# A change to a kernel

A Trainium2 kernel in Tile. Each change is traced through the code before it is run; then its result is given, and at the end why.

## The inputs

From the reference program:

~~~python
D_MODEL = 1024
BATCH = 1
SEQ = 128
DEPTH = 2
DEC_BATCH = 1
DEC_SEQ = 256
PAST_LEN = 128
GRID_W = 64
MLA_HEADS = 6
MLA_NOPE = 64
MLA_ROPE = 32
MLA_QK = MLA_NOPE + MLA_ROPE
MLA_V = 64
Q_LORA = 256
KV_LORA = 128
NA_HEADS = 6
NA_HD = 64
NA_KR = 8
NA_KW = 16
DF_HEADS = 4
DF_HD = 64
DF_QK = 32
MLA_W = MLA_HEADS * MLA_V
NA_W = NA_HEADS * NA_HD
DF_W = DF_HEADS * DF_HD
MIX_W = MLA_W + NA_W + DF_W
SPLIT_SIZES = (Q_LORA, KV_LORA, MLA_ROPE, NA_W, NA_W, NA_W, DF_W, DF_W, DF_W)
IN_COLS = Q_LORA + KV_LORA + MLA_ROPE + 3 * NA_W + 3 * DF_W
D_FF = -(-8 * D_MODEL // (3 * 256)) * 256
ROPE_BASE = 10000.0
EPS = 1e-6
Q_BLOCK = 128
NEG = -1e30
kernel_name = 'hybrid_mla_natten_diff_dit_step'
~~~

The reference program's inputs, by name, type and shape:

~~~text
x_prompt: float32 [1, 128, 1024]
x_sample: float32 [1, 256, 1024]
cache_mla_ckv: float32 [1, 2, 128, 128]
cache_mla_krope: float32 [1, 2, 128, 32]
cache_na_k: float32 [1, 2, 6, 128, 64]
cache_na_v: float32 [1, 2, 6, 128, 64]
cache_df_k: float32 [1, 2, 4, 128, 64]
cache_df_v: float32 [1, 2, 4, 128, 64]
c: float32 [1, 1024]
c_ctx: float32 [1024]
w_mod: float32 [2, 1024, 6144]
b_mod: float32 [2, 6144]
g_mix: float32 [2, 1024]
w_in: float32 [2, 1024, 2336]
g_qa: float32 [2, 256]
w_uq: float32 [2, 256, 576]
g_kva: float32 [2, 128]
w_ukv: float32 [2, 128, 768]
g_mla_q: float32 [2, 96]
g_mla_k: float32 [2, 96]
g_na_q: float32 [2, 64]
g_na_k: float32 [2, 64]
na_rpb: float32 [2, 6, 15, 31]
g_df_q: float32 [2, 32]
g_df_k: float32 [2, 32]
df_lq1: float32 [2, 32]
df_lk1: float32 [2, 32]
df_lq2: float32 [2, 32]
df_lk2: float32 [2, 32]
g_df_sub: float32 [2, 64]
w_out: float32 [2, 1024, 1024]
g_ffn: float32 [2, 1024]
w_gate: float32 [2, 1024, 2816]
w_up: float32 [2, 1024, 2816]
w_down: float32 [2, 2816, 1024]
~~~

## The kernel

This version passes the check below. Parts that the changes do not touch are left out, as marked.

~~~python
import math
from contextlib import ExitStack
import numpy as np
import concourse.bass as bass
import concourse.tile as tile
from concourse import mybir
from concourse._compat import with_exitstack
F32 = mybir.dt.float32
F32R = mybir.dt.float32r
AF = mybir.ActivationFunctionType
ALU = mybir.AluOpType
AX = mybir.AxisListType
P = 128
DM = 1024
KD = DM // P
NT = 384
NL = 256
# ... lines 18 to 23 left out
GRID_W = 64
CHUNKS = ((0, 416), (416, 384), (800, 384), (1184, 384), (1568, 512), (2080, 256))
PC_BMOD, PC_GMIX, PC_GFFN, PC_GQA, PC_GKVA, PC_NAQ, PC_NAK, PC_SUB, PC_MQ, PC_MK, PC_W = (
    0, 48, 56, 64, 66, 67, 68, 69, 70, 71, 72)
PR_MQ, PR_MK, PR_NAK, PR_DQ, PR_DK, PR_KVA, PR_L, PR_W = 0, 96, 192, 256, 288, 320, 448, 576
CA_CKV, CA_KR, CA_NAK, CA_NAV, CA_DFK, CA_DFV, CA_W = 0, 128, 160, 544, 928, 1184, 1440
KEY0 = {"P": 0, 0: 128, 1: 256, 2: 384}
@with_exitstack
def trunk(ctx: ExitStack, tc, xT_d, cv_d, pcol_d, prow_d, cache_d, dfk_d, rope_d, bias_d, ident_d,
          w_mod, w_in, w_uq, w_ukv, w_out, w_gate, w_up, w_down, yT_d, new_d):
    nc = tc.nc
    PSUM = bass.MemoryType.PSUM
    cst = ctx.enter_context(tc.tile_pool(name="cst", bufs=1))
    act = ctx.enter_context(tc.tile_pool(name="act", bufs=1))
    par = ctx.enter_context(tc.tile_pool(name="par", bufs=1))
    raw = ctx.enter_context(tc.tile_pool(name="raw", bufs=3))
    wsp = ctx.enter_context(tc.tile_pool(name="wsp", bufs=3))
    sm = ctx.enter_context(tc.tile_pool(name="sm", bufs=4))
    ps_m = ctx.enter_context(tc.tile_pool(name="ps_m", bufs=1, space=PSUM))
    cnt = [0]
    def nm(s):
        cnt[0] += 1
        return f"{s}_{cnt[0]}"
    def bank(pool, tag):
        return pool.tile([P, 512], F32, tag=tag, name=nm(tag))
    pools = {}
    def phase(name, **tags):
        if "es" in pools:
            pools["es"].close()
            pools.clear()
        pools["es"] = e = ExitStack()
        for t, n in tags.items():
            pools[t] = e.enter_context(tc.tile_pool(name=f"ps_{name}_{t}", bufs=n, space=PSUM))
    def acc(tag="a"):
        return bank(pools[tag], tag)
    def small(n):
        return sm.tile([P, 16], F32, tag="small", name=nm("small"), bufs=32)[:, :n]
    def tps():
        return bank(pools["t"], "t")
# ... lines 63 to 74 left out
    ident = cst.tile([P, P], F32, name="ident")
# ... lines 76 to 80 left out
    def load(src, shape):
        r = raw.tile([P, 2048], F32, tag="raw", name=nm("raw"))
        n = 1
        for s in shape:
            n *= s
        v = r[:, :n]
        if len(shape) == 2:
            v = v.rearrange("p (a b) -> p a b", a=shape[0])
        nc.sync.dma_start(v, src)
        return v
    def split(src, shape):
        a, b = shape
        hi = wsp.tile([P, 1024], F32R, tag="wh", name=nm("wh"))[:, :a * b].rearrange("p (a b) -> p a b", a=a)
        lo = wsp.tile([P, 1024], F32R, tag="wl", name=nm("wl"))[:, :a * b].rearrange("p (a b) -> p a b", a=a)
        nc.scalar.activation(hi, src, AF.Copy)
        nc.vector.tensor_tensor(lo, src, hi.bitcast(F32), op=ALU.subtract)
        return hi, lo
    w_order, w_ready, w_next = [], {}, [0]
    raws = {}
    def w_raw(key, src, shape):
        if key not in raws:
            raws[key] = load(src, shape)
# ... lines 103 to 113 stand in the diff
                        for sub, ww in ((0, w),) if w is not None else ((0, w_gate), (1, w_up)):
                            w_order.append(((name, l, mb + m, sub), (name, l, mb, sub),
                                            ww[l, :, mb * P:(mb + 2) * P].rearrange("(k p) c -> p k c", p=P), [KD, 256],
                                            slice(0, KD), slice(m * P, (m + 1) * P), (KD, P)))
            for m in range(KD):
                for kb in range(0, KF, 11):
# ... lines 120 to 123 left out
    def w_get(*key, ahead=2):
        want = next(i for i, o in enumerate(w_order) if o[0] == key)
        while w_next[0] <= min(want + ahead, len(w_order) - 1):
            k, rk, src, rs, ks, cs, shape = w_order[w_next[0]]
            r = w_raw(rk, src, rs)
            w_ready[k] = split(r[:, ks, cs], shape)
            w_next[0] += 1
        return w_ready.pop(key)
    def mm3(out, sh, sl, mh, ml, first, last):
        nc.tensor.matmul(out, sh, mh, start=first, stop=False)
        nc.tensor.matmul(out, sh, ml, start=False, stop=False)
        nc.tensor.matmul(out, sl, mh, start=False, stop=last)
    mods = [cst.tile([P, 48, 2], F32, name=f"mod{l}") for l in range(DEPTH)]
    aff = [cst.tile([P, 2, KD, 2], F32, name=f"aff{l}") for l in range(DEPTH)]
# ... lines 138 to 149 stand in the diff
                for i in range(2):
                    nc.sync.dma_start(t[:, i], w_mod[l, kb * P:(kb + 2) * P, cols[2 * i]:cols[2 * i] + 512].rearrange("(k p) c -> p k c", p=P))
                ws = [[t[:, g // 2, k, (g % 2) * n:(g % 2) * n + n] for g in range(4)] for k in range(2)]
            for k in range(kn):
                for g in range(4):
                    nc.tensor.matmul(pm[32 * g:32 * g + 32, :n], sv[:, kb + k, :], ws[k][g],
                                     start=(kb + k == 0), stop=(kb + k == KD - 1), tile_position=(0, 32 * g))
            yield
        ev = sm.tile([P, 512], F32, tag="mev", name=nm("mev"), bufs=1)
        nc.scalar.activation(ev[:, :n], pm[:, :n], AF.Copy)
        nb = n // P
        pt = tps().rearrange("p (b r) -> p b r", r=P)
        for b in range(nb):
            nc.tensor.transpose(pt[:, b, :], ev[:, b * P:(b + 1) * P], ident)
        for g in range(4):
            c0 = cols[g] // P
            nc.vector.tensor_tensor(
# ... lines 167 to 174 stand in the diff
    def mod_steps(n):
        while n > 0 and mod_q:
            try:
                next(mod_q[0])
                n -= 1
            except StopIteration:
                mod_q.pop(0)
    def mod_until(gen):
        while gen in mod_q:
            mod_steps(1)
    def mod_aff(l, i, k0, k1):
        c0, g0 = (8, PC_GMIX) if i == 0 else (32, PC_GFFN)
        nc.vector.scalar_tensor_tensor(
            aff[l][:, i, k0:k1], mods[l][:, c0 + k0:c0 + k1, :], 1.0,
            pcol[l][:, g0 + k0:g0 + k1].unsqueeze(2).to_broadcast([P, k1 - k0, 2]), op0=ALU.add, op1=ALU.mult)
    STREAMS = ((0, NL, 0), (NL, NT, 1))
    def norm_add(st, k):
        sq = sm.tile([P, NT], F32, tag="row", name=nm("sq"), bufs=6)
        nc.scalar.activation(sq, xT[:, k, :], AF.Square)
        if k == 0:
            st["acc"] = sq
        elif k < KD - 1:
# ... lines 197 to 209 stand in the diff
        nc.gpsimd.tensor_tensor(rs, ms, mhalf[:, :3], op=ALU.pow)
# ... lines 211 to 219 stand in the diff
            nc.vector.tensor_tensor(t, xT[:, k, :], bc, op=ALU.mult)
            for a, b, v in STREAMS:
                nc.vector.tensor_scalar(t[:, a:b], t[:, a:b], aff[l][:, 0, k, v:v + 1],
                                        mods[l][:, k, v:v + 1], op0=ALU.mult, op1=ALU.add)
            nc.scalar.activation(hh[:, k, :], t, AF.Copy)
            nc.vector.tensor_tensor(hl[:, k, :], t, hh[:, k, :].bitcast(F32), op=ALU.subtract)
# ... lines 226 to 240 left out
    def bc3(ap, n):
        return ap.unsqueeze(2).to_broadcast([P, ap.shape[1], n])
    def bcm(ap, n):
        return ap.unsqueeze(1).to_broadcast([P, n, ap.shape[1]])
# ... lines 245 to 251 left out
        nc.vector.tensor_tensor(out, out, tmp, op=ALU.add)
    w_plan()
    for l in range(DEPTH):
        pc = pcol[l]
        phase(f"in{l}", z=4, u=2, t=1)
        if l == 0:
            nst = {}
# ... lines 259 to 275 stand in the diff
        wk = es.enter_context(tc.tile_pool(name=f"wk{l}", bufs=2))
        def tok(n=576, dt=F32):
            return wk.tile([P, 576], dt, tag="tok", name=nm("tok"), bufs=6)[:, :n]
        def heads(ap, h):
            return ap.rearrange("p (h d) -> p h d", h=h)
# ... lines 281 to 295 stand in the diff
            g = prow[:, off:off + 32]
            nc.vector.tensor_tensor(tb[:, :, 0, :], rope[:, :, 0, :], bcm(g, 2), op=ALU.mult)
            t5, r5 = (v[:, :, 1, :].rearrange("p t (h s e) -> p t h s e", h=2, s=2) for v in (tb, rope))
            g4 = g.rearrange("p (h s e) -> p h s e", h=2, s=2)
            for s in range(2):
                nc.vector.tensor_tensor(t5[:, :, :, s, :], r5[:, :, :, s, :],
# ... lines 302 to 304 left out
        lp = sm.tile([P, 2, 32], F32, tag="lp", name=nm("lp"), bufs=1)
        lq = prow[:, PR_L:PR_L + 128].rearrange("p (a b c) -> p a b c", a=2, b=2)
        nc.vector.tensor_tensor(lp, lq[:, :, 0, :], lq[:, :, 1, :], op=ALU.mult)
        ls = small(2)
        nc.vector.tensor_reduce(ls, lp, axis=AX.X, op=ALU.add)
        le = small(2)
# ... lines 311 to 316 stand in the diff
        def pump(n):
# ... lines 318 to 327 stand in the diff
                    for k in range(2):
                        mm3(z[t][:, :n], hh[:, kb + k, s], hl[:, kb + k, s], wh[:, k, :], wl[:, k, :],
# ... lines 330 to 336 stand in the diff
        mskr = ws.tile([P, 4], F32, name=f"mskr{l}")
        nc.vector.tensor_copy(ckT[:, 0:P], cache[:, CA_CKV:CA_CKV + P])
        mla = [units(3, 96) for _ in range(2)]
        vm = ws.tile([P, 4, 6, 64], F32, name=f"vm{l}")
        def key_rope(i, src, tab):
            junk = wk.tile([P, 8, 32], F32, tag="rt", name=nm("rt"), bufs=3)
# ... lines 343 to 350 left out
        def done_a(t, z):
            ms = small(2)
            junk = tok()
            nc.scalar.activation(junk[:, 0:256], z[:, 0:256], AF.Square, scale=1.0 / 16, accum_out=ms[:, 0:1])
            nc.scalar.activation(junk[:, 256:384], z[:, 256:384], AF.Square, scale=128.0 ** -0.5, accum_out=ms[:, 1:2])
            rs = small(2)
# ... lines 357 to 367 left out
            def transposes():
                pt = tps()
                for j in range(3):
                    nc.tensor.transpose(pt[:, j * P:(j + 1) * P], n[:, j * P:(j + 1) * P], ident)
                for j in range(2):
                    nc.scalar.activation(cqT[:, j, t * P:(t + 1) * P], pt[:, j * P:(j + 1) * P], AF.Copy,
                                         scale=pc[:, PC_GQA + j:PC_GQA + j + 1])
                nc.scalar.activation(ckT[:, KEY0[t]:KEY0[t] + P], pt[:, 256:384], AF.Copy, scale=pc[:, PC_GKVA:PC_GKVA + 1])
            todo.append(transposes)
        def heads_T(which, n, c0, col):
            def half(j):
                pt = tps()[:96, :NT].rearrange("p (h t) -> p h t", h=3)
                for h in range(3):
                    nc.tensor.transpose(pt[:, h, :], n[:, 3 * j + h, :], ident)
                nc.scalar.activation(mla[j][which][:, :, c0:c0 + P], pt, AF.Copy, scale=col[:96, :])
            todo.append(lambda: half(0))
            todo.append(lambda: half(1))
        def up_q(t):
            s = slice(t * P, (t + 1) * P)
            zz = []
            ms = small(6)
            for c in range(2):
                zq = acc("u")
                for k in range(2):
                    nc.tensor.matmul(zq[:, :288], cqT[:, k, s], wuq[:, k, c * 288:(c + 1) * 288], start=(k == 0), stop=(k == 1))
                junk = tok()
                nc.scalar.activation(junk[:, :288], zq[:, :288], AF.Square)
                nc.vector.tensor_reduce(ms[:, 3 * c:3 * c + 3], heads(junk[:, :288], 3), axis=AX.X, op=ALU.add)
                zz.append(zq)
# ... lines 397 to 412 stand in the diff
            zz = []
            ms = small(6)
            for c in range(2):
                zk = acc("u")
                nc.tensor.matmul(zk[:, :384], ckT[:, k0:k0 + P], wukv[:, c * 384:(c + 1) * 384], start=True, stop=True)
                zv = heads(zk[:, :384], 3)
                jv = heads(tok(192), 3)
                nc.scalar.activation(jv, zv[:, :, 0:64], AF.Square, scale=96.0 ** -0.5)
                nc.vector.tensor_reduce(ms[:, 3 * c:3 * c + 3], jv, axis=AX.X, op=ALU.add)
                nc.scalar.activation(vm[:, i, 3 * c:3 * c + 3, :], zv[:, :, 64:128], AF.Copy)
                zz.append(zv)
            rs = small(6)
            rsqrt(rs, ms, mskr[:, i:i + 1])
            n = heads(tok(), 6)
            for c in range(2):
# ... lines 428 to 440 stand in the diff
                nc.scalar.activation(junk, z[:, :384], AF.Square, scale=1.0 if which == 0 else 0.125)
                ms = small(6)
                nc.vector.tensor_reduce(ms, heads(junk, 6), axis=AX.X, op=ALU.add)
                rs = small(6)
                rsqrt(rs, ms, 64 * EPS if which == 0 else EPS)
                n = tok(384)
                nc.vector.tensor_tensor(heads(n, 6), heads(z[:, :384], 6), bc3(rs, 64), op=ALU.mult)
                if which == 1 and t == 2:
                    nk = tok(384)
                    nc.gpsimd.tensor_tensor(heads(nk, 6), heads(n, 6), bcm(prow[:, PR_NAK:PR_NAK + 64], 6), op=ALU.mult)
                    nc.gpsimd.dma_start(new_d[l, :, CA_NAK:CA_NAK + 384], nk)
                def transposes():
                    pt = tps()[:, :NT].rearrange("p (h t) -> p h t", h=3)
                    for j in range(3):
                        nc.tensor.transpose(pt[:, j, :], n[:, j * P:(j + 1) * P], ident)
                    if which == 0:
                        nc.scalar.activation(qTn[:, :, t * P:(t + 1) * P], pt, AF.Copy, scale=pc[:, PC_NAQ:PC_NAQ + 1])
                    else:
# ... lines 459 to 466 stand in the diff
                nc.gpsimd.dma_start(new_d[l, :, CA_NAV:CA_NAV + 384], vn[:, 3].rearrange("p h d -> p (h d)"))
        g1(3, done_nv, 2)
        dfo = []
        def done_d(t, z):
            if not dfo:
                pump(len(todo))
                dfo.append(ws.tile([P, 3, 16, 32], F32, tag="m2", name=nm("dfo")))
            junk = tok(512)
# ... lines 475 to 478 left out
            rs = small(16)
# ... lines 480 to 483 left out
            for i, (tb, off) in enumerate((("dq", PR_DQ), ("dk", PR_DK))):
                hs = slice(8 * i, 8 * i + 8)
                if t < 2:
                    tmp = wk.tile([P, 8, 32], F32, tag="rt", name=nm("rt"), bufs=3)
                    rot_into(dfo[0][:, t, hs, :], n[:, hs, :], 8, tabs[tb][:, t], tmp)
                else:
# ... lines 490 to 503 stand in the diff
        ol = act.tile([P, KD, NT], F32R, tag="hl", name=nm("ol"))
# ... lines 505 to 527 stand in the diff
            st = {}
            def lat(i, t):
                def s1():
                    if i == 0 and t == 0:
                        st["pT"] = [wk.tile([P, 3, NL], F32, tag="pT", name=nm("pT"), bufs=4) for _ in range(2)]
                        if biased:
                            st["bias"] = wk.tile([P, 2, 6, 64], F32, tag="bias", name=nm("bias"))
                            nc.sync.dma_start(st["bias"], bias_d[l, :, h0:h0 + 2])
                    ps = acc("s")[:, :NT]
                    nc.tensor.matmul(ps, qs[i][:, t * P:(t + 1) * P], ks[i][:, 0:NT], start=True, stop=True)
                    if biased:
# ... lines 539 to 547 stand in the diff
                return s1, s2, None
            def own():
                def s1():
                    maps = []
                    for i in range(2):
                        if biased or i == 0:
# ... lines 554 to 562 stand in the diff
                def s3():
                    po = acc("o")
                    for b in range(3):
                        for i in range(2):
                            nc.tensor.matmul(po[64 * i:64 * i + 64, 0:NL], v[:, b, h0 + i, :], st["pT"][i][:, b, :],
                                             start=(b == 0), stop=(b == 2), tile_position=(0, 64 * i))
# ... lines 569 to 579 left out
        def df_unit(h):
            qd, kd = dfu[h] = units(2, P, F32R)
# ... lines 582 to 584 left out
            nc.scalar.activation(kd[:, :, 0:P], kc, AF.Copy)
            nc.vector.tensor_tensor(kd[64:, :, 0:P], kc[64:], kd[64:, :, 0:P].bitcast(F32), op=ALU.subtract)
            def tile_T(t):
                src = dfo[0][:, t].rearrange("p (i a) d -> p i a d", i=2)[:, :, 2 * h:2 * h + 2, :]
                sts = []
                for i in range(2):
# ... lines 591 to 597 stand in the diff
                def second():
                    pt = tps().rearrange("p (i a t) -> p i a t", i=2, a=2)
                    for i in range(2):
                        for a in range(2):
                            w = sts[i][:, a, 1 - i:5 - i, :].rearrange("p s d -> p (s d)")
                            nc.tensor.matmul(pt[:, i, a, :], w, identr, start=True, stop=True)
# ... lines 604 to 613 left out
        def df_steps(h):
            st = {}
            def part(t):
                nk = NT if t < 2 else P
                nb = nk // P
                def s1():
                    qd, kd = dfu[h]
                    while ready[h]:
                        pump(1)
# ... lines 623 to 645 stand in the diff
                def s3():
# ... lines 647 to 656 stand in the diff
                    rsqrt(rs, ms, EPS)
                    if h % 2 == 0:
# ... lines 659 to 665 stand in the diff
                            kt = 6 + h // 2
                            nc.scalar.activation(oh[:, kt, :], pt, AF.Copy, scale=subg)
                            nc.vector.scalar_tensor_tensor(ol[:, kt, :], pt, subg, oh[:, kt, :].bitcast(F32),
                                                           op0=ALU.mult, op1=ALU.subtract)
                        todo.append(last)
# ... lines 671 to 673 left out
        def mla_pair(j):
            hs = [2 * j, 2 * j + 1]
# ... lines 676 to 679 left out
        at = {}
        for j in range(2):
            mla_pair(j)
        at[len(steps)] = 0
        mla_pair(2)
        at[len(steps)] = 1
        na_pair(0)
        df_steps(0)
        at[len(steps)] = 2
        na_pair(1)
        df_steps(1)
        at[len(steps)] = 3
# ... lines 692 to 698 stand in the diff
                df_unit(at[i])
            if i < len(steps):
                steps[i][0]()
            if 2 <= i < len(steps) + 2:
                steps[i - 2][1]()
# ... lines 704 to 727 stand in the diff
        sh2 = mods[l][:, 24:32, :]
        nc.scalar.activation(fh[:, :, NT:], sh2, AF.Copy)
        nc.vector.tensor_tensor(fl[:, :, NT:], sh2, fh[:, :, NT:].bitcast(F32), op=ALU.subtract)
# ... lines 731 to 736 stand in the diff
                wh, wl = w_get("gu", l, m, sub)
                po = acc()
# ... lines 739 to 761 stand in the diff
            for kb in (0, 6, 11, 17):
                wh, wl = w_get("down", l, m, kb)
                for k in range(6 if kb in (0, 11) else 5):
                    mm3(po[:, :NT], wh[:, k, :], wl[:, k, :], uh[:, kb + k, :], ul[:, kb + k, :],
                        kb + k == 0, kb + k == KF - 1)
# ... lines 767 to 780 stand in the diff
def _bias_index():
    p = np.arange(P)
    half, cq = p // GRID_W, p % GRID_W
    u = np.arange(6)
    ck = np.arange(GRID_W)
# ... lines 786 to 800 left out
def kernel(**inputs):
# ... lines 802 to 814 left out
    prow = np.concatenate([a["g_mla_q"], a["g_mla_k"], a["g_na_k"], a["g_df_q"], a["g_df_k"], a["g_kva"],
# ... lines 816 to 820 left out
    cache = np.concatenate([a["cache_mla_ckv"][0].transpose(0, 2, 1), a["cache_mla_krope"][0],
# ... lines 822 to 825 left out
    bias = rpb[:, :, _bias_index()].transpose(0, 2, 1, 3, 4)
# ... lines 827 to 838 left out
    for n, v in feeds.items():
        v = np.ascontiguousarray(v)
        arrays[f"in_{n}"] = v
        args.append(nc.dram_tensor(f"in_{n}", v.shape, mybir.dt.from_np(v.dtype), kind="ExternalInput").ap())
    for n, s in outs.items():
        args.append(nc.dram_tensor(f"out_{n}", s, F32, kind="ExternalOutput").ap())
# ... lines 845 to 856 left out
~~~

## The check

Each version is built for the chip and then run in the instruction-level simulator with its race detector on. The run must end, and the outputs must be finite and agree with the reference within bounds. A version can fail by a data race, a semaphore race, a deadlock, NaN or inf, wrong values, a read of memory that it has not written, or a refusal by the build. The simulator fills memory that was never written with NaN and refuses most reads of bytes that still belong to an earlier tile. Tile gives a tile its slot at its first write; tiles of one tag take their slots in the order in which the code first writes them, while other ready work may be reordered; a deadlock over slots is found when the kernel is built. The race detector takes semaphore waits and drains, with what follows from them, as order. Queue order serves between TensorE's matmuls and transposes, except in the row-tile case below; on another engine it does not order a compute instruction's write after an earlier compute instruction's read, whatever the distance. It also counts as data races, when nothing orders them, two engines on one PSUM bank and 32-partition quadrant, reads included; two matmuls from different row tiles of one tiling mode into one bank and quadrant; and two Pool instructions in which different Q7 cores both read or both write the same 16 partitions, the cores being counted from each operand's start partition. A wait on an engine's compute instruction covers its earlier compute instructions. Most reads of SBUF or PSUM bytes last written under another tensor's name are refused, padding included.

## Change 1, to the kernel above

~~~diff
--- before.py
+++ after.py
@@ -103,11 +103,13 @@
         return raws[key]
     def w_plan():
         for l in range(DEPTH):
-            for c0, n in CHUNKS:
-                for kb in range(0, KD, 2):
-                    w_order.append((("in", l, c0, kb), ("in", l, c0, kb // 4),
-                                    w_in[l, kb // 4 * 512:(kb // 4 + 1) * 512, c0:c0 + n].rearrange("(k p) c -> p k c", p=P), [4, n],
-                                    slice(kb % 4, kb % 4 + 2), slice(0, n), (2, n)))
+            blocks = [(c0, n, kb) for c0, n in CHUNKS for kb in range(0, KD, 2)]
+            if l == 0:
+                blocks[2:6] = blocks[4:6] + blocks[2:4]
+            for c0, n, kb in blocks:
+                w_order.append((("in", l, c0, kb), ("in", l, c0, kb // 4),
+                                w_in[l, kb // 4 * 512:(kb // 4 + 1) * 512, c0:c0 + n].rearrange("(k p) c -> p k c", p=P), [4, n],
+                                slice(kb % 4, kb % 4 + 2), slice(0, n), (2, n)))
             for name, w, nt in (("out", w_out, KD), ("gu", None, KF)):
                 for mb in range(0, nt, 2):
                     for m in range(2):
@@ -138,12 +140,12 @@
     pcol = [cst.tile([P, PC_W], F32, name=f"pcol{l}") for l in range(DEPTH)]
     for l in range(DEPTH):
         nc.gpsimd.dma_start(pcol[l], pcol_d[l])
-    def mod_set(l, cols, n):
+    def mod_set(l, cols, n, pre=()):
         pm = bank(ps_m, "m")
         kn = 512 // n
         for kb in range(0, KD, kn):
             if kn == 1:
-                w = load(w_mod[l, kb * P:(kb + 1) * P, cols[0]:cols[0] + 2048], [2048])
+                w = pre[kb] if kb < len(pre) else load(mod_rows(l, kb, cols[0]), [2048])
                 ws = [[w[:, g * n:(g + 1) * n] for g in range(4)]]
             else:
                 t = raw.tile([P, 2, 2, 512], F32, tag="raw", name=nm("raw"))
@@ -167,8 +169,10 @@
                 mods[l][:, c0:c0 + nb, :], pt[:, :nb, 32 * g:32 * g + 2],
                 pcol[l][:, PC_BMOD + c0:PC_BMOD + c0 + nb].unsqueeze(2).to_broadcast([P, nb, 2]), op=ALU.add)
     mod_q = []
-    def mod_full(l, q):
-        yield from mod_set(l, [q * 2048 + g * 512 for g in range(4)], 512)
+    def mod_rows(l, kb, c0):
+        return w_mod[l, kb * P:(kb + 1) * P, c0:c0 + 2048]
+    def mod_full(l, q, pre=()):
+        yield from mod_set(l, [q * 2048 + g * 512 for g in range(4)], 512, pre)
         if q != 1:
             mod_aff(l, q // 2, 0, KD)
         yield
@@ -197,13 +201,12 @@
             nc.vector.tensor_tensor(st["acc"], st["acc"], sq, op=ALU.add)
         else:
             st["last"] = sq
-    def norm_rstd(st, tag, fill=lambda n: None):
+    def norm_rstd(st, tag):
         pm = acc(tag)
         for i, sq in enumerate((st["acc"], st["last"])):
             for t in range(3):
                 nc.tensor.matmul(pm[:, t:t + 1], sq[:, t * P:(t + 1) * P], ones[:, 0:1],
                                  start=(i == 0 and t == 0), stop=(i == 1 and t == 2))
-            fill(1)
         ms = small(3)
         nc.vector.tensor_scalar(ms, pm[:, :3], 1.0 / DM, EPS, op0=ALU.mult, op1=ALU.add)
         rs = small(3)
@@ -211,9 +214,10 @@
         dg = sm.tile([P, 3, P], F32, tag="row", name=nm("dg"), bufs=6)
         for t in range(3):
             nc.vector.tensor_scalar(dg[:, t, :], ident, rs[:, t:t + 1], None, op0=ALU.mult)
+        yield
         bc = acc(tag)
         nc.tensor.matmul(bc[:, :NT], ones, dg, start=True, stop=True)
-        return bc[:, :NT]
+        yield bc[:, :NT]
     def norm_apply(l, bc, hh, hl, k0, k1):
         for k in range(k0, k1):
             t = sm.tile([P, NT], F32, tag="row", name=nm("nt"), bufs=6)
@@ -259,17 +263,29 @@
             for k in range(KD):
                 norm_add(nst, k)
             bc1s = sm.tile([P, NT], F32, tag="row", name="bc1s", bufs=6)
-            nc.scalar.activation(bc1s, norm_rstd(nst, "u"), AF.Copy)
+            nc.scalar.activation(bc1s, list(norm_rstd(nst, "u"))[1], AF.Copy)
             hh = act.tile([P, KD, NT], F32R, tag="hh", name=nm("hh"))
             hl = act.tile([P, KD, NT], F32R, tag="hl", name=nm("hl"))
+            z0 = {}
             for h in range(2):
                 for _ in mod_set(0, [h * 512, h * 512 + 256, 1024 + h * 512, 1024 + h * 512 + 256], 256):
                     pass
                 mod_aff(0, 0, 4 * h, 4 * h + 4)
                 norm_apply(0, bc1s, hh, hl, 4 * h, 4 * h + 4)
-            mod_gens = {}
+                if h == 0:
+                    for ci in range(2):
+                        c0, n = CHUNKS[ci]
+                        z0[ci] = [acc("z" if ci == 0 or t == 0 else "u") for t in range(3)]
+                        for kb in (0, 2):
+                            wh, wl = w_get("in", 0, c0, kb, ahead=1 if (ci, kb) < (1, 2) else 0)
+                            for t in range(3):
+                                for k in range(2):
+                                    s = slice(t * P, (t + 1) * P)
+                                    mm3(z0[ci][t][:, :n], hh[:, kb + k, s], hl[:, kb + k, s], wh[:, k, :], wl[:, k, :],
+                                        kb + k == 0, False)
+            mod_gens, early = {}, []
             for key in ((0, 1), (0, 2), (1, 0), (1, 1), (1, 2)):
-                mod_gens[key] = mod_full(*key)
+                mod_gens[key] = mod_full(*key, pre=early if key == (1, 1) else ())
                 mod_q.append(mod_gens[key])
         es = ExitStack()
         ws = es.enter_context(tc.tile_pool(name=f"ws{l}", bufs=1))
@@ -281,15 +297,16 @@
         def units(h, dims, dt=F32):
             return (ws.tile([P, 3, NT], dt, tag="qu", name=nm("qu"), bufs=3)[:dims, :h, :],
                     ws.tile([P, 3, 512], dt, tag="ku", name=nm("ku"), bufs=3)[:dims, :h, :])
+        dma = nc.sync if l == 0 else nc.gpsimd
         cache = ws.tile([P, 160], F32, name=f"cache{l}")
-        nc.gpsimd.dma_start(cache, cache_d[l, :, 0:160])
+        dma.dma_start(cache, cache_d[l, :, 0:160])
         prow = par.tile([P, PR_W], F32, tag="prow", name=nm("prow"))
         nc.gpsimd.dma_start(prow, prow_d[l:l + 1, :].to_broadcast([P, PR_W]))
         wuq = ws.tile([P, 2, 576], F32, tag="m1", name=nm("wuq"))
-        nc.gpsimd.dma_start(wuq, w_uq[l].rearrange("(k p) c -> p k c", p=P))
+        dma.dma_start(wuq, w_uq[l].rearrange("(k p) c -> p k c", p=P))
         m2 = ws.tile([P, 1536], F32, tag="m2", name=nm("m2"))
         wukv = m2[:, 768:]
-        nc.gpsimd.dma_start(wukv, w_ukv[l])
+        dma.dma_start(wukv, w_ukv[l])
         tabs = {}
         for name, off in (("mq", PR_MQ + 64), ("mk", PR_MK + 64), ("dq", PR_DQ), ("dk", PR_DK)):
             tb = par.tile([P, 2, 2, 32], F32, tag="tab" + name, name=nm("tab"))
@@ -311,6 +328,8 @@
         nc.scalar.activation(le, ls, AF.Exp)
         lam = par.tile([P, 1], F32, tag="lam", name=nm("lam"))
         nc.vector.tensor_scalar(lam, le[:, 0:1], le[:, 1:2], lam_init, op0=ALU.subtract, op1=ALU.add)
+        nlam = par.tile([P, 1], F32, tag="nlam", name=nm("nlam"))
+        nc.vector.tensor_scalar(nlam, lam, -1.0, None, op0=ALU.mult)
         subg = par.tile([P, 1], F32, tag="subg", name=nm("subg"))
         nc.vector.tensor_scalar(subg, pc[:, PC_SUB:PC_SUB + 1], 1.0 - lam_init, None, op0=ALU.mult)
         todo = []
@@ -318,10 +337,12 @@
             for _ in range(n):
                 if todo:
                     todo.pop(0)()
-        def g1(ci, done, n_pump):
+        slot = [0]
+        def g1(ci, done, every):
             c0, n = CHUNKS[ci]
-            z = [acc("z") for _ in range(3)]
-            for kb in range(0, KD, 2):
+            begun = l == 0 and ci < 2
+            z = z0[ci] if begun else [acc("z") for _ in range(3)]
+            for kb in range(4 if begun else 0, KD, 2):
                 wh, wl = w_get("in", l, c0, kb)
                 for t in range(3):
                     s = slice(t * P, (t + 1) * P)
@@ -330,7 +351,9 @@
                             kb + k == 0, kb + k == KD - 1)
                     if kb == KD - 2:
                         done(t, z[t])
-                pump(n_pump)
+                    slot[0] += 1
+                    if slot[0] % every == 0:
+                        pump(1)
         cqT = m2[:, :768].rearrange("p (k t) -> p k t", k=2)
         ckT = ws.tile([P, 512], F32, name=f"ckT{l}")
         krt = ws.tile([P, 4, 32], F32, name=f"krt{l}")
@@ -397,16 +420,17 @@
             rs = small(6)
             rsqrt(rs, ms, 96 * EPS)
             n = heads(tok(), 6)
+            tail = n[:, :, 64:96]
+            tmp, tmp2 = (wk.tile([P, 8, 32], F32, tag="rt", name=nm("rt"), bufs=3)[:, :6, :] for _ in range(2))
             for c in range(2):
-                nc.vector.tensor_tensor(n[:, 3 * c:3 * c + 3, :], heads(zz[c][:, :288], 3), bc3(rs[:, 3 * c:3 * c + 3], 96), op=ALU.mult)
-            tail = n[:, :, 64:96]
+                hs = slice(3 * c, 3 * c + 3)
+                zv = heads(zz[c][:, :288], 3)
+                nc.vector.tensor_tensor(n[:, hs, 0:64], zv[:, :, 0:64], bc3(rs[:, hs], 64), op=ALU.mult)
+                nc.vector.tensor_tensor(tmp2[:, hs, :], zv[:, :, 64:96], bc3(rs[:, hs], 32), op=ALU.mult)
             if t < 2:
-                tmp = wk.tile([P, 8, 32], F32, tag="rt", name=nm("rt"), bufs=3)[:, :6, :]
-                tmp2 = wk.tile([P, 8, 32], F32, tag="rt", name=nm("rt"), bufs=3)[:, :6, :]
-                nc.gpsimd.tensor_copy(tmp2, tail)
                 rot_into(tail, tmp2, 6, tabs["mq"][:, t], tmp)
             else:
-                nc.vector.tensor_tensor(tail, tail, bcm(prow[:, PR_MQ + 64:PR_MQ + 96], 6), op=ALU.mult)
+                nc.vector.tensor_tensor(tail, tmp2, bcm(prow[:, PR_MQ + 64:PR_MQ + 96], 6), op=ALU.mult)
             heads_T(0, n, t * P, pc[:, PC_MQ:PC_MQ + 1])
         def up_kv(i):
             k0 = KEY0["P"] if i == 0 else KEY0[i - 1]
@@ -428,13 +452,13 @@
                 nc.vector.tensor_tensor(n[:, 3 * c:3 * c + 3, 0:64], zz[c][:, :, 0:64], bc3(rs[:, 3 * c:3 * c + 3], 64), op=ALU.mult)
             nc.vector.tensor_tensor(n[:, :, 64:96], bcm(krt[:, i, :], 6), bc3(rs, 32), op=ALU.mult)
             heads_T(1, n, k0, pc[:, PC_MK:PC_MK + 1])
-        g1(0, done_a, 0)
-        todo += [lambda: up_kv(0), lambda: up_q(0), lambda: up_kv(1), lambda: up_q(1), lambda: up_kv(2),
-                 lambda: up_q(2), lambda: up_kv(3)]
+        g1(0, done_a, 100)
+        for f, i in ((up_kv, 0), (up_q, 0), (up_kv, 1), (up_q, 1), (up_kv, 2), (up_q, 2), (up_kv, 3)):
+            todo += [lambda f=f, i=i: f(i), lambda: None]
         qTn, kTn = units(3, P)
         vn = ws.tile([P, 4, 6, 64], F32, name=f"vn{l}")
-        nc.gpsimd.dma_start(kTn[:, :, 0:P], cache_d[l, :, CA_NAK:CA_NAK + 384].rearrange("p (a b) -> p a b", a=3))
-        nc.gpsimd.dma_start(vn[:, 0].rearrange("p h d -> p (h d)"), cache_d[l, :, CA_NAV:CA_NAV + 384])
+        dma.dma_start(kTn[:, :, 0:P], cache_d[l, :, CA_NAK:CA_NAK + 384].rearrange("p (a b) -> p a b", a=3))
+        dma.dma_start(vn[:, 0].rearrange("p h d -> p (h d)"), cache_d[l, :, CA_NAV:CA_NAV + 384])
         def done_n(which):
             def done(t, z):
                 junk = tok(384)
@@ -459,8 +483,8 @@
                         nc.scalar.activation(kTn[:, :, KEY0[t]:KEY0[t] + P], pt, AF.Copy, scale=pc[:, PC_NAK:PC_NAK + 1])
                 todo.append(transposes)
             return done
-        g1(1, done_n(0), 1)
-        g1(2, done_n(1), 1)
+        g1(1, done_n(0), 2)
+        g1(2, done_n(1), 2)
         def done_nv(t, z):
             nc.scalar.activation(vn[:, 1 + t].rearrange("p h d -> p (h d)"), z[:, :384], AF.Copy)
             if t == 2:
@@ -490,14 +514,14 @@
                     nc.vector.tensor_tensor(dfo[0][:, t, hs, :], n[:, hs, :], bcm(prow[:, off:off + 32], 8), op=ALU.mult)
             if t == 2:
                 nc.gpsimd.dma_start(new_d[l, :, CA_DFK:CA_DFK + 256], dfo[0][:, t, 8:16, :].rearrange("p h d -> p (h d)"))
-        g1(4, done_d, 2)
+        g1(4, done_d, 1)
         vd = ws.tile([P, 4, 4, 64], F32, tag="m1", name=nm("vd"))
         nc.gpsimd.dma_start(vd[:, 0].rearrange("p h d -> p (h d)"), cache_d[l, :, CA_DFV - 256:CA_DFV])
         def done_dv(t, z):
             nc.scalar.activation(vd[:, 1 + t].rearrange("p h d -> p (h d)"), z[:, :256], AF.Copy)
             if t == 2:
                 nc.gpsimd.dma_start(new_d[l, :, CA_DFV:CA_DFV + 256], vd[:, 3].rearrange("p h d -> p (h d)"))
-        g1(5, done_dv, 2)
+        g1(5, done_dv, 1)
         pump(len(todo))
         phase(f"at{l}", s=3, o=2, t=2)
         oh = act.tile([P, KD, NT], F32R, tag="hh", name=nm("oh"))
@@ -505,23 +529,25 @@
         def softmax(maps):
             n = sum(ps.shape[1] for ps in maps)
             nk = maps[0].shape[2]
-            mx = small(n)
-            e = wk.tile([P, NT], F32, tag="e", name=nm("e"), bufs=5)[:, :n * nk].rearrange("p (n k) -> p n k", n=n)
-            su = small(n)
-            i = 0
+            mx, su, r = small(n), small(n), small(n)
+            es_ = []
             for ps in maps:
+                i = len(es_)
                 nc.vector.tensor_reduce(mx[:, i:i + ps.shape[1]], ps, axis=AX.X, op=ALU.max, negate=True)
+                if nk == NT or i == 0:
+                    e = wk.tile([P, NT], F32, tag="e", name=nm("e"), bufs=5)
                 for j in range(ps.shape[1]):
-                    nc.scalar.activation(e[:, i, :], ps[:, j, :], AF.Exp, bias=mx[:, i:i + 1], accum_out=su[:, i:i + 1])
-                    i += 1
-            r = small(n)
+                    i = len(es_)
+                    es_.append(e if nk == NT else e[:, i * nk:(i + 1) * nk])
+                    nc.scalar.activation(es_[i], ps[:, j, :], AF.Exp, bias=mx[:, i:i + 1], accum_out=su[:, i:i + 1])
             nc.vector.reciprocal(r, su)
-            return e, r
+            return es_, su, r
         def blocks_T(e):
-            n = e.shape[1] // P
-            pt = tps()[:, :n * P].rearrange("p (b t) -> p b t", t=P)
-            for b in range(n):
-                nc.tensor.transpose(pt[:, b, :], e[:, b * P:(b + 1) * P], ident)
+            if not isinstance(e, list):
+                e = [e[:, b:b + P] for b in range(0, e.shape[1], P)]
+            pt = tps()[:, :len(e) * P].rearrange("p (b t) -> p b t", t=P)
+            for b, x in enumerate(e):
+                nc.tensor.transpose(pt[:, b, :], x, ident)
             return pt
         steps = []
         def pair_steps(kt, qs, ks, v, h0, biased):
@@ -539,9 +565,11 @@
                         u0 = 2 - 2 * t
                         nc.vector.tensor_tensor(ps[:, P:NT], ps[:, P:NT],
                                                 st["bias"][:, i, u0:u0 + 4, :].rearrange("p u c -> p (u c)"), op=ALU.add)
-                    e, r = softmax([ps.unsqueeze(1)])
-                    e = e[:, 0, :]
-                    nc.vector.tensor_scalar(e, e, r, None, op0=ALU.mult)
+                    (e,), _, r = softmax([ps.unsqueeze(1)])
+                    if t == 1:
+                        nc.gpsimd.tensor_tensor(e, e, r.to_broadcast([P, NT]), op=ALU.mult)
+                    else:
+                        nc.vector.tensor_scalar(e, e, r, None, op0=ALU.mult)
                     st[i, t] = e
                 def s2():
                     nc.scalar.activation(st["pT"][i][:, :, t * P:(t + 1) * P], blocks_T(st[i, t]), AF.Copy)
@@ -554,9 +582,9 @@
                             ps = acc("s")[:, :NL].rearrange("p (n k) -> p n k", n=2)
                             maps.append(ps[:, 0:1, :] if biased else ps)
                         nc.tensor.matmul(ps[:, 0 if biased else i, :], qs[i][:, NL:NT], ks[i][:, NT:512], start=True, stop=True)
-                    e, r = softmax(maps)
-                    nc.vector.tensor_tensor(e, e, bc3(r, P), op=ALU.mult)
-                    st["own"] = e.rearrange("p n k -> p (n k)")
+                    st["own"], _, r = softmax(maps)
+                    for i, e in enumerate(st["own"]):
+                        nc.vector.tensor_scalar(e, e, r[:, i:i + 1], None, op0=ALU.mult)
                 def s2():
                     st["pTc"] = wk.tile([P, 2, P], F32, tag="pTc", name=nm("pTc"))
                     nc.scalar.activation(st["pTc"], blocks_T(st["own"]), AF.Copy)
@@ -591,7 +619,7 @@
                     st = tok(320, F32R).rearrange("p (a s d) -> p a s d", a=2, s=5)
                     sb = src[:, i].unsqueeze(2).to_broadcast([P, 2, 2, 32])
                     nc.scalar.activation(st[:, :, 0:2, :], sb, AF.Copy)
-                    nc.vector.tensor_tensor(st[:, :, 2:4, :], sb, st[:, :, 0:2, :].bitcast(F32), op=ALU.subtract)
+                    nc.gpsimd.tensor_tensor(st[:, :, 2:4, :], sb, st[:, :, 0:2, :].bitcast(F32), op=ALU.subtract)
                     if i == 0:
                         nc.scalar.activation(st[:, :, 4, :], src[:, 0], AF.Copy)
                     sts.append(st)
@@ -623,23 +651,18 @@
                     if t == 0:
                         st["o"] = acc("o")[:, :192]
                     kr = slice(0, NT) if t < 2 else slice(NT, 512)
-                    ee = []
-                    if t < 2:
-                        for a in range(2):
-                            ps = acc("s")[:, :NT]
-                            nc.tensor.matmul(ps, qd[:, a, t * P:(t + 1) * P], kd[:, a, kr], start=True, stop=True)
-                            e, r = softmax([ps.unsqueeze(1)])
-                            ee.append((e[:, 0, :], r))
-                    else:
-                        ps = acc("s")[:, :NL].rearrange("p (n k) -> p n k", n=2)
-                        for a in range(2):
-                            nc.tensor.matmul(ps[:, a, :], qd[:, a, t * P:(t + 1) * P], kd[:, a, kr], start=True, stop=True)
-                        e, r = softmax([ps])
-                        ee = [(e[:, a, :], r[:, a:a + 1]) for a in range(2)]
-                    (e1, r1), (e2, r2) = ee
-                    nc.vector.tensor_scalar(e2, e2, r2, lam, op0=ALU.mult, op1=ALU.mult)
-                    nc.vector.scalar_tensor_tensor(e1, e1, r1, e2, op0=ALU.mult, op1=ALU.subtract)
+                    maps = []
+                    for a in range(2):
+                        if t < 2 or a == 0:
+                            ps = acc("s")[:, :NT if t < 2 else NL].rearrange("p (n k) -> p n k", k=nk)
+                            maps.append(ps)
+                        nc.tensor.matmul(ps[:, a if t == 2 else 0, :], qd[:, a, t * P:(t + 1) * P], kd[:, a, kr], start=True, stop=True)
+                    (e1, e2), su, r = softmax(maps)
+                    c = small(1)
+                    nc.vector.scalar_tensor_tensor(c, su[:, 0:1], nlam, r[:, 1:2], op0=ALU.mult, op1=ALU.mult)
+                    nc.vector.scalar_tensor_tensor(e1, e2, c, e1, op0=ALU.mult, op1=ALU.add)
                     st[t] = e1
+                    st["r", t] = r[:, 0:1]
                 def s2():
                     st["p", t] = wk.tile([P, 3, NL], F32, tag="pT", name=nm("pTd"), bufs=4)[:, :nb, :P]
                     nc.scalar.activation(st["p", t], blocks_T(st[t]), AF.Copy)
@@ -647,10 +670,13 @@
                     for b in range(nb):
                         nc.tensor.matmul(st["o"][:, t * 64:(t + 1) * 64], st["p", t][:, b, :], vd[:, b if t < 2 else 3, h, :],
                                          start=(b == 0), stop=(b == nb - 1))
+                    if t == 0:
+                        st["n"] = tok(192)
+                    nc.scalar.activation(st["n"][:, t * 64:(t + 1) * 64], st["o"][:, t * 64:(t + 1) * 64], AF.Copy, scale=st["r", t])
                     if t < 2:
                         return
                     junk = tok(192)
-                    nc.scalar.activation(junk, st["o"], AF.Square, scale=0.125)
+                    nc.scalar.activation(junk, st["n"], AF.Square, scale=0.125)
                     ms = small(3)
                     nc.vector.tensor_reduce(ms, heads(junk, 3), axis=AX.X, op=ALU.add)
                     rs = small(3)
@@ -659,7 +685,7 @@
                         outs[h // 2] = wk.tile([P, NT], F32, tag="e", name=nm("dn"), bufs=5)
                     n = outs[h // 2]
                     nc.vector.tensor_tensor(n.rearrange("p (t i d) -> p t i d", t=3, i=2)[:, :, h % 2, :],
-                                            heads(st["o"], 3), bc3(rs, 64), op=ALU.mult)
+                                            heads(st["n"], 3), bc3(rs, 64), op=ALU.mult)
                     if h % 2 == 1:
                         def last():
                             pt = blocks_T(n).rearrange("p b t -> p (b t)")
@@ -692,7 +718,15 @@
         na_pair(2)
         df_steps(2)
         df_steps(3)
-        n_mod = 27 if l == 0 else 12
+        n_mod = 18 if l == 0 else 15
+        head_start = {}
+        def out_part(m, po, k0, k1):
+            if m not in head_start:
+                head_start[m] = (po, w_get("out", l, m, 0, ahead=1))
+            po, (wh, wl) = head_start[m]
+            for k in range(k0, k1):
+                mm3(po[:, :NT], wh[:, k, :], wl[:, k, :], oh[:, k, :], ol[:, k, :], k == 0, k == KD - 1)
+            return po
         due = 0
         for i in range(len(steps) + 3):
             if i in at:
@@ -704,24 +738,27 @@
             pump(1)
             if 3 <= i and steps[i - 3][2]:
                 steps[i - 3][2]()
-            while due < n_mod * (i + 1) // len(steps):
+            while due < n_mod * (i + 3) // len(steps):
                 mod_steps(1)
                 due += 1
+            if i == len(steps) - 1:
+                mod_until(mod_gens[(l, 1)])
+                mod_until(mod_gens[(l, 2)])
+            if i == len(steps):
+                out_part(0, bank(ps_m, "m"), 0, 7)
+            if i == len(steps) + 1:
+                out_part(1, acc("o"), 0, 7)
         pump(len(todo))
-        mod_until(mod_gens[(l, 1)])
-        mod_until(mod_gens[(l, 2)])
         es.close()
-        phase(f"ff{l}", a=6, t=1)
         es = ExitStack()
         ff = es.enter_context(tc.tile_pool(name=f"ff{l}", bufs=1))
         fh = ff.tile([P, KD, NT + 2], F32R, name=f"fh{l}")
         fl = ff.tile([P, KD, NT + 2], F32R, name=f"fl{l}")
         nst = {}
         for m in range(KD):
-            wh, wl = w_get("out", l, m, 0)
-            po = acc()
-            for k in range(KD):
-                mm3(po[:, :NT], wh[:, k, :], wl[:, k, :], oh[:, k, :], ol[:, k, :], k == 0, k == KD - 1)
+            if m == 2:
+                phase(f"ff{l}", a=6, t=1)
+            po = out_part(m, None, 7, KD) if m < 2 else out_part(m, acc(), 0, KD)
             gated(l, m, po, 16)
             gain_split(l, m, fh, fl)
             norm_add(nst, m)
@@ -731,6 +768,7 @@
         rb = ff.tile([P, NT], F32, name=f"rb{l}")
         uh = ff.tile([P, KF, NT], F32R, name=f"uh{l}")
         ul = ff.tile([P, KF, NT], F32R, name=f"ul{l}")
+        waiting = []
         for m in range(KF):
             pos = []
             for sub in range(2):
@@ -739,23 +777,32 @@
                 for k in range(KD):
                     mm3(po[:, :NT + 2], wh[:, k, :], wl[:, k, :], fh[:, k, :], fl[:, k, :], k == 0, k == KD - 1)
                 pos.append(po)
+            waiting.append((m, pos))
             if m == 0:
-                nc.scalar.activation(rb, norm_rstd(nst, "a"), AF.Copy)
-            pp = []
-            for po in pos:
-                sc = small(2)
-                nc.vector.tensor_copy(sc, po[:, NT:NT + 2])
-                t = sm.tile([P, NT], F32, tag="row", name=nm("gt"), bufs=6)
-                nc.vector.tensor_tensor(t, po[:, :NT], rb, op=ALU.mult)
-                pp.append((t, sc))
-            (g, gs), (u, us) = pp
-            for a, b, v in STREAMS:
-                nc.scalar.activation(g[:, a:b], g[:, a:b], AF.Silu, bias=gs[:, v:v + 1])
-                nc.vector.scalar_tensor_tensor(u[:, a:b], u[:, a:b], us[:, v:v + 1], g[:, a:b], op0=ALU.add, op1=ALU.mult)
-            nc.scalar.activation(uh[:, m, :], u, AF.Copy)
-            nc.vector.tensor_tensor(ul[:, m, :], u, uh[:, m, :].bitcast(F32), op=ALU.subtract)
+                rstd = norm_rstd(nst, "a")
+                next(rstd)
+                continue
+            if m == 1:
+                nc.scalar.activation(rb, next(rstd), AF.Copy)
+            for mm, pos in waiting:
+                pp = []
+                for po in pos:
+                    sc = small(2)
+                    nc.vector.tensor_copy(sc, po[:, NT:NT + 2])
+                    t = sm.tile([P, NT], F32, tag="row", name=nm("gt"), bufs=6)
+                    nc.vector.tensor_tensor(t, po[:, :NT], rb, op=ALU.mult)
+                    pp.append((t, sc))
+                (g, gs), (u, us) = pp
+                for a, b, v in STREAMS:
+                    nc.scalar.activation(g[:, a:b], g[:, a:b], AF.Silu, bias=gs[:, v:v + 1])
+                    nc.vector.scalar_tensor_tensor(u[:, a:b], u[:, a:b], us[:, v:v + 1], g[:, a:b], op0=ALU.add, op1=ALU.mult)
+                nc.scalar.activation(uh[:, mm, :], u, AF.Copy)
+                nc.vector.tensor_tensor(ul[:, mm, :], u, uh[:, mm, :].bitcast(F32), op=ALU.subtract)
+            waiting = []
         if l + 1 < DEPTH:
-            mod_until(mod_gens[(l + 1, 0)])
+            for i in range(2):
+                early.append(act.tile([P, 2048], F32, tag=("hh", "hl")[i], name=nm("early")))
+                nc.gpsimd.dma_start(early[i], mod_rows(l + 1, i, 2048))
         nst = {}
         for m in range(KD):
             po = acc()
@@ -767,14 +814,20 @@
             gated(l, m, po, 40)
             if l + 1 < DEPTH:
                 norm_add(nst, m)
+                if m < 7:
+                    mod_steps(1 if m < 5 else 2)
             else:
                 nc.gpsimd.dma_start(yT_d[:, m, :], xT[:, m, :])
         if l + 1 < DEPTH:
+            assert mod_gens[(l + 1, 0)] not in mod_q[1:]
+            mod_steps(1)
+            rstd = norm_rstd(nst, "a")
+            next(rstd)
+            mod_steps(1)
+            bc = next(rstd)
+            mod_steps(1)
             hh = act.tile([P, KD, NT], F32R, tag="hh", name=nm("hh"))
             hl = act.tile([P, KD, NT], F32R, tag="hl", name=nm("hl"))
-            mod_steps(2)
-            bc = norm_rstd(nst, "a", mod_steps)
-            mod_steps(2)
             norm_apply(l + 1, bc, hh, hl, 0, KD)
         es.close()
     phase("end")
~~~

### Trace

1. The hunks in order.
- `w_plan`: layer 0 reorders blocks 2 to 5 of `w_order`.
- `mod_set`/`mod_full`: optional `pre` tiles replace raw loads.
- `norm_rstd` becomes a generator with two yields.
- Layer 0 start: chunks 0 and 1 begin after the first half of the norm, in `z0`, on tags `z` and `u`.
- Some loads move to `nc.sync`; `nlam` is new; `g1` pumps by slot count.
- `up_q`: tail through `tmp2`.
- `softmax` returns a list, `su`, `r`; differential heads use `c` and scale at evacuation through `st["n"]`.
- Step loop: `n_mod` 18/15, `(i + 3)`, `mod_until` moved to `i == len(steps) - 1`, `out_part(0)` on the `ps_m` bank, `out_part(1)` on `o`.
- Feed-forward: m=0 evacuation deferred to m=1, `early` tiles on tags `hh`/`hl`, mod steps moved into the down loop.

2. Does the weight order agree with the calls? With c0 = 0 and 416, blocks 0..7 are (0:0,2,4,6),(416:0,2,4,6). After the slice assignment they are 0:0, 0:2, 416:0, 416:2, 0:4, 0:6, 416:4, 416:6. The z0 calls take indices 0 to 3 with ahead 1,1,1,0, so nothing past index 3 is split before the second `mod_set`. `g1(0)` then takes 4 and 5, `g1(1)` 6 and 7. Agreed.

3. PSUM in phase `in0`: z=4, u=2, t=1 plus m is 8 banks. z0[0] takes three z; z0[1] takes one z and two u. The two earlier u tiles (`pm`, `bc` of `norm_rstd`) end with the copy into `bc1s`. `todo` holds three transposes before `up_kv(0)`. `g1(0)` makes slots 1..6 with no pump; `g1(1)` makes 7..12 and pumps at 8, 10, 12, which are those transposes. So `up_kv` first asks for u in `g1(2)`, after `done_n(0)` has read both u banks. Each bank has one `start` at kb+k==0, so the open groups do not clear one another's bits. `hh[:, 0..3]` is written by `norm_apply(..., 0, 4)` before the first matmuls.

4. `softmax`: with nk=384 each map gets its own `e`; with nk=128 one `e` is allocated at i==0 and cut at 0 and 128. `blocks_T` accepts both forms. For the differential heads, e1 + e2·c with c = −lam·su1/su2 is su1 times the normalised difference, and the later `scale=st["r", t]` divides by su1. All of `st["n"]` is written for t=0,1,2 before Square reads it. `nlam` is written before the steps. In `up_q`, `n[:, :, 64:96]` is written from `tmp2` in either branch, and `tmp2` is filled by both c trips. These all agree.

5. How many yields does one full mod generator have? `kn = 512 // n` is 1, so the kb loop gives 8 yields, then evacuation, `mod_aff` and the `yield` in `mod_full`: 9. The generator leaves `mod_q` only on a tenth `next`, and in `mod_steps` that `StopIteration` does not lower n:
`mod_q.pop(0)` and the loop goes on to the next generator.

6. Run layer 0. The queue is (0,1),(0,2),(1,0),(1,1),(1,2). By `i == len(steps) - 1`, `due` has reached at least 18, since 18·(len+2)//len is at least 18. If it is exactly 18, (0,2) is at its ninth yield and still in `mod_q`. `mod_until(mod_gens[(l, 2)])` then calls `mod_steps(1)`: `next` raises, (0,2) is popped, n is still 1, and `next` on (1,0) runs kb=0. If it is 19 or more, (1,0) has been started by the `due` loop already. Either way (1,0) is open when `i == len(steps)` arrives, whatever the left-out lines make of the number of steps.

7. What does an open (1,0) hold? `pm = bank(ps_m, "m")`, with `ps_m` at `bufs=1`. Its first matmul gave it the only slot. Its eight accumulating matmuls and the `ev` copy all access that tile, so the slot frees only after the ninth step.

8. Next, `out_part(0, bank(ps_m, "m"), 0, 7)` asks for the same tag. Its first matmul needs the slot that (1,0) holds. Could (1,0) finish before it? The remaining calls in the step loop are few: the `due` target at `i = len + 2` is 18·(len+5)//len, about 20 for some forty steps, and reaching eight or more extra steps would need a len near ten. The printed steps alone exceed that: four differential heads of three parts (t = 0, 1, 2) are twelve, and six pairs add latent and own steps. So most of (1,0) remains for the down loop, `mod_steps(1 if m < 5 else 2)`.

9. May Tile reorder those later steps ahead of the blocked `out_part(0)`? Their matmuls do not read `po`, so the question is what their loads need. Each is `load(...)` on tag `raw`, three slots, first written in code order. Before the down-loop loads stand the raws of the output weights, all of gate/up and the first down weights. A raw is released by its splits, which need `wh`/`wl` slots, three each. Those slots are released by matmuls.

10. Gate/up matmuls contract over `fh[:, k, :]` for all k, k=0 included. `fh[:, 0, :]` comes from `gain_split(l, 0, ...)` after `gated` reads `po` of `out_part(0, 7..8)`. That accumulation cannot start while (1,0) holds the bank. With gate/up unable to run, at most three splits and three raws can be outstanding, and there are 22 m trips with two sub-blocks. The mod raws in the down loop are therefore never loaded. The cycle is: `po` → slot of `pm` → last mod step → raw slot → gate/up splits → `wh` slot → gate/up matmul → `fh[:, 0]` → `po`. Reordering does not break it.

11. Was it so before? The old `mod_until` also slipped a step of (1,0), but no other tile asked for the `m` bank: the old output projection used `acc()` from `a`. The new sharing makes the slip fatal.

12. Remaining places. `norm_rstd` yields twice and each caller advances it twice. `early[i]` takes the `hh`/`hl` slot after `oh`/`ol` have their last readers emitted; the first (1,1) steps that read it are emitted before the new `hh` is written. `out_part(1)` holds one `o` bank beside the last head's `st["o"]`, two slots. For layer 1, (1,2) is the last generator, so popping it starts nothing.

13. Weighing: the one fault found is the single `m` bank claimed by `out_part(0)` while generator (1,0) still accumulates in it. It holds on every schedule and is a cycle over slots. The forecast is a deadlock, reported when the kernel is built.

Verdict before the run: it deadlocks (chance of passing: 4 in 100).

### Result

The version deadlocked.

~~~text
DeadlockException: Deadlock detected!
Tile early_1013_4698 (needed by I-4699, InstDMACopy from kernel.py::805) is waiting for a slot of tag 'hh' of pool 'act' (bufs=1); all of that tag's slots are held by oh_304_1451.
Tile early_1014_4700 (needed by I-4701, InstDMACopy from kernel.py::805) is waiting for a slot of tag 'hl' of pool 'act' (bufs=1); all of that tag's slots are held by ol_305_1452.
Tile m_722_2690 (needed by I-2691, InstMatmult from kernel.py::135) is waiting for a slot of tag 'm' of pool 'ps_m' (bufs=1); all of that tag's slots are held by m_716_2666.
Tile raw_781_3158 (needed by I-3159, InstDMACopy from kernel.py::89) is waiting for a slot of tag 'raw' of pool 'raw' (bufs=3); all of that tag's slots are held by raw_760_3005, raw_764_3048, raw_777_3127.
Tile wh_767_3054 (needed by I-3056, InstActivation from kernel.py::95) is waiting for a slot of tag 'wh' of pool 'wsp' (bufs=3); all of that tag's slots are held by wh_300_1391, wh_761_3007, wh_765_3050.
If the tiles on a line above must be live at the same time, raise bufs= for their tag or give some of them another tag.
  line 898, in kernel: with tile.TileContext(nc, schedule_with_timeline_sim=True) as tc:
~~~

## Trying a fix

Steps 6 to 8 found this fault. m_722, needed by I-2691 at line 135, is the bank of out_part(0); m_716 belongs to generator (1,0). At an estimated 42 steps, the `due` loop also reaches 19 at i == len(steps), so `mod_until` alone is not enough.

~~~diff
--- before.py
+++ after.py
@@ -186,5 +186,6 @@
     def mod_until(gen):
         while gen in mod_q:
-            mod_steps(1)
+            if next(mod_q[0], mod_q) is mod_q:
+                mod_q.pop(0)
     def mod_aff(l, i, k0, k1):
         c0, g0 = (8, PC_GMIX) if i == 0 else (32, PC_GFFN)
@@ -739,5 +740,5 @@
             if 3 <= i and steps[i - 3][2]:
                 steps[i - 3][2]()
-            while due < n_mod * (i + 3) // len(steps):
+            while due < min(n_mod, n_mod * (i + 3) // len(steps)):
                 mod_steps(1)
                 due += 1
~~~

In layer 0 the `due` loop now emits exactly 18 modulation steps, and `mod_until` removes (0, 2) without entering (1, 0). The bank is free for `out_part(0)`; the down loop then supplies 5 + 4 = 9 steps for (1, 0). Layer 1 needs its remaining 6 + 9 = 15. The main risk is a hidden race or slot shortage in the differential heads or the early tiles, which the first build did not reach. Chance of passing: 82 in 100.

The patched version passed the check.

The pass confirms that the two edits together remove the deadlock; neither was run alone, and the patched version was not run on a chip. The estimate of 42 steps rests partly on left-out lines. The forecast's "which the first build did not reach" is too wide: most of the work of layer 0's steps precedes the blocked `out_part(0)` in the code, and the message names both early tiles as waiting. The patch cures the fault and gives up only the unintended early start of (1,0). `mod_steps` still starts the next generator after a pop, which the end of layer 0 uses.

## Why change 1 failed

The rule is Tile's slot allocation: a tile takes its slot at its first write, and with `bufs=1` the next tile of the tag waits until every access of the earlier one is done. It is seen in the pool's declaration and in the message. Before the change the output projection took its banks with `acc()` from tag `a`, so an open generator on `m` could not block it.

On a chip. The build stops while the instructions are being ordered, so no program exists and nothing reaches a chip.

The trace in hindsight. The forecast of a deadlock was right. Steps 5 to 8 found the shared bank, and steps 9 and 10 closed the cycle. Step 7 miscounts where it says "eight accumulating matmuls": each of the eight `kb` trips issues four, one for each `g`, so there are 32; its conclusion about the slot stands. Step 11 is false where it says "The old `mod_until` also slipped a step of (1,0)". There `n_mod` was 27, three times nine, so before that call the `due` loop had already popped (0,2) and run (1,0); neither (0,1) nor (0,2) was still in `mod_q`, and the call ran no step. The conclusion survives, since the old output projection used `acc()`. Step 8 counts steps whose loops are partly left out, and step 10 rests on `gated` and `gain_split`, whose bodies are not printed. The result settles the doubt in step 9: reordering did not break the cycle. The pass of the patched version bears out that the early start of (1,0) was the fault and that no second one lay behind it in the check.

To carry over. When a change moves a tile onto a one-slot tag shared with a queued generator, count the generator's yields against the step budget, and check whether popping a finished generator silently starts the next one before the new tile's first write.
